# A change to a kernel

A Trainium2 kernel in raw Bass. Each change is traced through the code before it is run; then its result is given, and at the end why.

## The inputs

From the reference program:

~~~python
D_MODEL = 1024
BATCH = 1
SEQ = 512
DEPTH = 2
GRID_W = 64
Q_BLOCK = 128
NORM_EPS = 1e-6
ROPE_THETA = 10000.0
HY_D = 256
HY_ORDER = 2
HY_EMB = 33
HY_BANDS = (HY_EMB - 1) // 2
HY_FILTER_HIDDEN = 64
HY_DECAY_TARGET = 1e-2
HY_FAST_DECAY_PCT = 0.3
HY_SLOW_DECAY_PCT = 1.5
GQA_HEADS = 8
GQA_KV_HEADS = 2
GQA_HEAD_DIM = 64
MLA_HEADS = 4
MLA_Q_RANK = 256
MLA_KV_RANK = 128
MLA_NOPE_DIM = 64
MLA_ROPE_DIM = 32
MLA_V_DIM = 64
D_MIX = HY_D + GQA_HEADS * GQA_HEAD_DIM + MLA_HEADS * MLA_V_DIM
D_FF = 2816
IN_SPLITS = ((HY_ORDER + 1) * HY_D, GQA_HEADS * GQA_HEAD_DIM, GQA_KV_HEADS * GQA_HEAD_DIM,
             GQA_KV_HEADS * GQA_HEAD_DIM, MLA_Q_RANK, MLA_KV_RANK, MLA_ROPE_DIM)
D_IN = 1952
kernel_name = 'hybrid_hyena_gqa_mla_encoder'
F32 = jnp.float32
~~~

The reference program's inputs, by name, type and shape:

~~~text
x: float32 [1, 512, 1024]
mix_pre_norm: float32 [2, 1024]
w_in: float32 [2, 1024, 1952]
hy_conv_w: float32 [2, 3, 768]
hy_conv_b: float32 [2, 768]
hy_filt_w1: float32 [2, 33, 64]
hy_filt_b1: float32 [2, 64]
hy_filt_freq1: float32 [2, 64]
hy_filt_w2: float32 [2, 64, 64]
hy_filt_b2: float32 [2, 64]
hy_filt_freq2: float32 [2, 64]
hy_filt_w3: float32 [2, 64, 1024]
hy_skip: float32 [2, 2, 256]
gqa_q_norm: float32 [2, 64]
gqa_k_norm: float32 [2, 64]
mla_q_a_norm: float32 [2, 256]
mla_w_uq: float32 [2, 256, 384]
mla_kv_a_norm: float32 [2, 128]
mla_w_ukv: float32 [2, 128, 512]
hy_out_norm: float32 [2, 256]
gqa_out_norm: float32 [2, 512]
mla_out_norm: float32 [2, 256]
w_out: float32 [2, 1024, 1024]
mix_post_norm: float32 [2, 1024]
ffn_pre_norm: float32 [2, 1024]
w_up: float32 [2, 1024, 5632]
ffn_conv_w: float32 [2, 3, 5632]
ffn_conv_b: float32 [2, 5632]
w_down: float32 [2, 2816, 1024]
ffn_post_norm: float32 [2, 1024]
~~~

## The kernel

This version passes the check below. Parts that the changes do not touch are left out, as marked.

~~~python
from contextlib import ExitStack
import concourse.bass as bass
import numpy as np
from concourse import mybir
F32 = mybir.dt.float32
F32R = mybir.dt.float32r
ACT = mybir.ActivationFunctionType
ALU = mybir.AluOpType
AX = mybir.AxisListType
P = 128
DM, T, DEPTH = 1024, 512, 2
DC = DM // P
TC = T // P
GRID_W = 64
EPS = 1e-6
HD, HEMB, HHID = 256, 33, 64
GH, GKV, GD = 8, 2, 64
MH, MQR, MKVR, MN, MR, MV = 4, 256, 128, 64, 32, 64
MD = MN + MR
DFF = 2816
FC = DFF // P
D_IN = 3 * HD + GH * GD + 2 * GKV * GD + MQR + MKVR + MR
NF = T // 2
WIN = -(-D_IN // P)
# ... lines 25 to 30 left out
assert C_MKR == WIN - 1 and D_IN - C_MKR * P == MR
ITEM = 8
I_OUT = WIN
I_UP = I_OUT + DC
# ... lines 35 to 40 stand in the diff
for _name, _n in (("mix_pre", DC), ("hy_w", 18), ("hy_b", 6), ("skip", 4), ("mqa", 2), ("mkva", 1),
                  ("g_out", DC), ("mix_post", DC), ("ffn_pre", DC), ("ffn_post", DC), ("gq", 1), ("gk", 1)):
# ... lines 43 to 47 left out
PML = 3 * P
# ... lines 49 to 51 left out
class Chain:
    def __init__(self, eng, sem):
        self.eng, self.sem, self.n = eng, sem, 0
    def do(self, ins):
        ins.then_inc(self.sem, 1)
        self.n += 1
# ... lines 58 to 62 left out
def build(nc, a, out):
    ctx = ExitStack()
    with ctx:
        def sb(name, shape, dt=F32, scope=ctx):
            return scope.enter_context(nc.sbuf_tensor(name, shape, dt))
        def sem(name):
            return ctx.enter_context(nc.semaphore(name))
        xT = sb("xT", [P, DC, T])
        raw = sb("raw", [P, 2, ITEM * P])
        wh = sb("wh", [P, 2, ITEM * P], F32R)
        wl = sb("wl", [P, 2, ITEM * P], F32R)
        ident = sb("ident", [P, P])
# ... lines 75 to 77 left out
        perm_m = sb("perm_m", [MD, MD])
        rope = sb("rope", [P, 4, T])
        rbc = sb("rbc", [P, T])
        std = sb("std", [P, T])
        rr = sb("rr", [P, 2, T])
        sq = sb("sq", [P, 2, T])
        acc = sb("acc", [P, T])
        yt = sb("yt", [P, 2, T])
        pad = sb("pad", [P, 2, T + 2])
# ... lines 87 to 94 stand in the diff
        with ExitStack() as s:
            gh = sb("gh", [P, DC, T], F32R, s)
            gl = sb("gl", [P, DC, T], F32R, s)
        prob = sb("prob", [P, 2, TC, T])
# ... lines 99 to 104 stand in the diff
            fprod = sb("fprod", [P, T], F32, s)
        with ExitStack() as s:
            xio = sb("xio", [P, TC, DM], F32, s)
# ... lines 108 to 118 stand in the diff
        kb = sb("kb", [P, GKV, T], F32R)
        vg = sb("vg", [P, TC, 3 * GD])
        cq = sb("cq", [P, 2, T])
        ckv = sb("ckv", [P, T])
        kr = sb("kr", [P, T])
        with ExitStack() as s:
# ... lines 125 to 140 left out
        with ExitStack() as s:
            with ExitStack() as s2:
                q2 = sb("q2", [P, 2, T], F32R, s2)
                ckh = sb("ckh", [P, T], F32R, s2)
                ckl = sb("ckl", [P, T], F32R, s2)
                cqh = sb("cqh", [P, 2, T], F32R, s2)
                cql = sb("cql", [P, 2, T], F32R, s2)
                uqr = sb("uqr", [P, 2, MH * MD], F32, s2)
                uqh = sb("uqh", [P, 2, MH * MD], F32R, s2)
                uql = sb("uql", [P, 2, MH * MD], F32R, s2)
                ukr = sb("ukr", [P, T], F32, s2)
                ukh = sb("ukh", [P, T], F32R, s2)
                ukl = sb("ukl", [P, T], F32R, s2)
# ... lines 154 to 156 left out
            mv = sb("mv", [P, TC, 2, 3 * MV], F32, s)
            probT1 = sb("probT1", [P, TC, T], F32, s)
# ... lines 159 to 165 stand in the diff
                     "evac", "conv1", "conv_done", "nsq", "nstat", "nstd", "nrm", "nperm", "roped", "vtr", "vcopy",
                     "khi", "klo",
                     "f_mm", "f_arg", "f_sin", "fc_mm", "fc_done", "fd_mm", "fd_copy", "fd_done",
                     "ha_mm", "hu_copy", "he_mm", "ho_mm", "he_copy", "h_prod", "hc_mm", "h_done",
                     "q2hi", "q2lo", "s_tile", "nmax", "p_ready", "pt_tile", "pt_act", "pt_dve", "pv", "y_head",
                     "mhi", "mlo", "kr_copy", "b7_full", "b7_free",
# ... lines 172 to 179 left out
        def one(w, lay):
            return w[bass.ds(lay, 1)]
        GROUPS = [(uc, 0, 2, 0), (qf, 0, 4, 2), (cq, 0, 2, 6)]
# ... lines 183 to 186 left out
        assert len(B7) == 2 * GH
        HEADS = GH + MH
        @block.sync
# ... lines 190 to 195 stand in the diff
            x_quarter(0)
# ... lines 197 to 207 stand in the diff
                    (PM["hy_b"], 0, a["hy_conv_b"]), (PM["skip"], 0, a["hy_skip"].rearrange("l k n -> l (k n)")),
# ... lines 209 to 214 left out
            for row, tile, v in rows:
                sp.dma_start(stage[row:row + v.shape[1] // P, tile, :, :],
                             v.rearrange("l (k p) -> k l p", p=P)).then_inc(S["par_in"], 16)
            for n, m in (("gqa_q_norm", "gq"), ("gqa_k_norm", "gk")):
# ... lines 219 to 246 stand in the diff
                sp.dma_start(TF[:], a["c_tf"]).then_inc(S["tab_in"], 16)
                sp.dma_start(TI[:], a["c_ti"]).then_inc(S["tab_in"], 16)
                with sp.Fori(4, WIN - 3, 2) as i:
                    for j in range(2):
                        item(lay, i + j, w_in[bass.ds(lay, 1), :, :, bass.ds((i + j) * P, P)])
# ... lines 252 to 271 left out
                for i in range(2):
                    item(lay, ITEMS + i, w_in[DEPTH - 1:DEPTH, :, :, i * P:(i + 1) * P])
            res = out.rearrange("b (c p) d -> p (b c) d", p=P)
            for c in range(TC):
                sp.wait_ge(S["o_copy"], 2 * c + 2)
                sp.dma_start(res[:, c, :], xio[:, c, :]).then_inc(S["out_sem"], 16)
# ... lines 278 to 291 stand in the diff
                                        ALU.subtract).then_inc(S["lo_ready"], 1)
# ... lines 293 to 299 stand in the diff
            pool.sem_inc(S["x_new"], DC)
            with pool.Fori(0, DEPTH) as lay:
                with pool.Fori(2, I_OUT - 1, 2) as n:
                    for slot in range(2):
                        lo(lay * ITEMS + n + slot, slot)
# ... lines 305 to 331 left out
        def _(act):
            A = nc.scalar.activation
            def hi(lay, n, slot):
                g = lay * ITEMS + n
                act.wait_ge(S[f"raw{slot}"], lay * (8 * ITEMS) + n * 8 + (16 - 8 * slot))
                act.wait_ge(S["pe_item"], g + 1)
                A(wh[:, slot, :], raw[:, slot, :], ACT.Copy).then_inc(S["hi_ready"], 1)
# ... lines 339 to 346 left out
            def tables(name):
                nc.scalar.preload_act_table_set(name)
            def prep(q, off):
                for c in range(DC):
# ... lines 351 to 354 left out
                    A(sq[:, c % 2, :], xT[:, c, :], ACT.Square).then_inc(S["xsq"], 1)
                act.wait_ge(S["xsq_used"], q * DC + DC)
                inverse_root(rbc[:], std[:], ps[:, 1, :], DM).then_inc(S["rbc_ready"], 1)
            def ysquare(lay, b, m):
# ... lines 359 to 361 left out
                A(sq[:, m % 2, :], ps[:, m, :], ACT.Square).then_inc(S["ysq"], 1)
                if m < 2:
                    A(yt[:, m, :], ps[:, m, :], ACT.Copy).then_inc(S["ycopy"], 1)
# ... lines 365 to 390 stand in the diff
                col = lay * PML
                def par(name, i=0):
                    return pm[:, bass.ds(col + (PM[name] + i), 1)]
                def conv1(i):
                    act.wait_ge(S["evac"], lay * WIN + i + 1)
                    A(uc[:, i, :], pad[:, i % 2, 1:T + 1], ACT.Identity, scale=par("hy_w", 6 + i),
                      bias=par("hy_b", i)).then_inc(S["conv1"], 1)
                nsq_n = [0]
                def squares(i, src):
                    act.wait_ge(S["evac"], lay * WIN + i + 1)
# ... lines 401 to 426 left out
                def u_copy(o):
                    act.wait_ge(S["ha_mm"], lay * 2 + o + 1)
                    A(ut[:].rearrange("p (b c) d -> p b (c d)", b=2), ps[:, 4:6, :], ACT.Copy).then_inc(S["hu_copy"], 1)
# ... lines 430 to 433 left out
                for t in range(WIN + 2):
# ... lines 435 to 456 left out
                    if t == 5:
# ... lines 458 to 466 stand in the diff
                    if t == C_K + 4:
                        act.wait_ge(S["h_prod"], lay * 2 + 2)
                        act.wait_ge(S["mla_in"], lay * 32 + 32)
                        q_hi(0)
                        q_hi(1)
                        for dst, src in ((uqh, uqr), (ukh, ukr)):
                            A(dst[:], src[:], ACT.Copy).then_inc(S["mhi"], 1)
                    if t == WIN:
                        act.wait_ge(S["h_done"], lay * 2 + 2)
                        act.wait_ge(S["nrm"], lay * 7 + 6)
                        A(cqh[:], cq[:], ACT.Copy).then_inc(S["mhi"], 1)
                    if t == WIN + 1:
                        act.wait_ge(S["nrm"], lay * 7 + 7)
                        A(ckh[:], ckv[:], ACT.Copy).then_inc(S["mhi"], 1)
                gsq_n = [0]
                def group_squares(g):
                    src, c0, n, _ = GROUPS[g]
                    for c in range(n):
                        k = gsq_n[0]
                        gsq_n[0] += 1
                        if k >= 2:
                            act.wait_ge(S["gsq_used"], lay * DC + k - 1)
                        A(sq[:, k % 2, :], src[:, c, :], ACT.Square).then_inc(S["gsq"], 1)
                def group_root(g):
                    act.wait_ge(S["gstat"], lay * 3 + g + 1)
                    if g:
                        act.wait_ge(S["y_norm"], lay * DC + GROUPS[g][3])
                    inverse_root(rbc[:], std[:], ps[:, 7, :], GROUPS[g][2] * P).then_inc(S["gstd"], 1)
                    act.wait_ge(S["gstd"], lay * 3 + g + 1)
                def group_hi(g):
                    src, _, n, c0 = GROUPS[g]
                    for c in range(n):
                        act.wait_ge(S["y_norm"], lay * DC + c0 + c + 1)
                        A(yh[:, c0 + c, :], src[:, c, :], ACT.Copy).then_inc(S["ygh"], 1)
                def kr_copies():
                    act.wait_ge(S["roped"], lay * 6 + 6)
                    for hh in range(MH):
                        A(mkf[MN:MD, hh, :], kr[MN:MD, :], ACT.Copy).then_inc(S["kr_copy"], 1)
# ... lines 505 to 517 left out
                def denominators(h):
# ... lines 519 to 524 left out
                    inverse_root(rr[o_rows, h % 2, :], std[o_rows, :], ps[d_rows, 6, :], 1,
                                 bias=False).then_inc(S["head_inv"], 1)
                exps(0)
                for h in range(HEADS):
# ... lines 529 to 534 left out
                        denominators(h - 1)
# ... lines 536 to 551 stand in the diff
                group_squares(2)
                group_root(2)
                group_hi(2)
                for m in range(DC):
                    act.wait_ge(S["pe_item"], lay * ITEMS + I_OUT + m + 3)
# ... lines 557 to 562 left out
                with act.Fori(0, FC) as j:
                    r = lay * FC + j
                    def tap(k):
                        act.wait_ge(S["f_evac"], r * 2 + k + 3)
                        A(cv[:, k, :], pad[:, k, 1:T + 1], ACT.Identity,
                          scale=pm[:, bass.ds(col + j + (PM["ffn_w1"] + k * FC), 1)],
                          bias=pm[:, bass.ds(col + j + (PM["ffn_b"] + k * FC), 1)]).then_inc(S["f_conv1"], 1)
# ... lines 570 to 578 left out
                for m in range(DC):
# ... lines 580 to 582 left out
                    act.wait_ge(S["pe_item"], lay * ITEMS + I_DOWN + 3 * m + 2 + 3)
# ... lines 584 to 587 left out
            for c in range(TC):
                for b in range(2):
                    k = 2 * c + b
                    act.wait_ge(S["o_tr"], k + 1)
                    A(xio[:, c, b * T:(b + 1) * T], ps[:, 4 + k % 4, :], ACT.Copy).then_inc(S["o_copy"], 1)
# ... lines 593 to 604 stand in the diff
                    pe.wait_ge(S[f"x_in{c // 2}"], 16)
                if c >= 4:
                    pe.wait_ge(S["x_first"], c - 3)
                for t in range(TC):
# ... lines 609 to 620 stand in the diff
                if i >= 2:
# ... lines 622 to 629 stand in the diff
            def stat_post(lay, b):
                pe.wait_ge(S["ysq_used"], (lay * 2 + b) * DC + DC)
                pe.wait_ge(S["ycopy"], (lay * 2 + b) * 2 + 2)
                mm(ps[:, 0, :], ones[:], acc[:], start=True, stop=True).then_inc(S["stat_post"], 1)
            def tiles(lay, n, slot, bank, tile_n, rh, rl, k0, start, stop, cols=P, gate=None, ks=None):
                g = lay * ITEMS + n
                pe.wait_ge(S["hi_ready"], g + 1)
                pe.wait_ge(S["lo_ready"], g + 3)
# ... lines 638 to 648 left out
            with pe.Fori(0, DEPTH) as lay:
                def item(t):
                    if t >= 2:
                        pe.wait_ge(S["evac"], lay * WIN + t - 1)
                    cols = min(P, D_IN - t * P)
                    def gate(k):
                        if t == 0:
                            square_sum(lay * 2, k)
                            pe.wait_ge(S["gh_ready"], lay * 2 * DC + k + 1)
                            pe.wait_ge(S["gl_ready"], lay * 2 * DC + k + 1)
                    if t == 1:
                        pe.wait_ge(S["rbc_ready"], lay * 2 + 1)
                    tiles(lay, t, t % 2, t % 2, DC, gh, gl, 0, True, True, cols, gate)
# ... lines 662 to 673 stand in the diff
                        ins = mm(ps[:, b + d, :].rearrange("p (o n) -> p o n", o=2), h2[:, lo:lo + 2 * P - 1:2], w[:, d, :, :],
                                 start=True, stop=True)
                    ins.then_inc(S["fc_mm"], 1)
                def filt_spec(k):
                    b = 4 + 2 * (k % 2)
                    if k == 0:
                        pe.wait_ge(S["tab_in"], lay * 32 + 32)
# ... lines 681 to 683 left out
                    src = hsum if k < 2 else hdif
# ... lines 685 to 689 left out
                def h_turn(o):
                    if o == 0:
                        pe.wait_ge(S["fd_done"], lay * 4 + 4)
                        pe.wait_ge(S["conv_done"], lay * 6 + 2)
                    else:
                        pe.wait_ge(S["h_done"], lay * 2 + 1)
                    for j in range(4):
                        par_, c = divmod(j, 2)
                        for cc in range(2):
                            t0 = 2 * P * c + par_
                            at = (j % 2) * HD + cc * P
                            ins = nc.tensor.transpose(ps[:, 4 + j // 2, at:at + P], uc[:, cc, t0:t0 + 2 * P - 1:2], ident[:])
                    ins.then_inc(S["ha_mm"], 1)
# ... lines 703 to 711 left out
                def h_inverse(o):
                    pe.wait_ge(S["h_prod"], lay * 2 + o + 1)
                    for cc in range(2):
                        for par_ in range(2):
                            spec = fa if par_ == 0 else fb
                            for k in range(4):
                                ri, fc = divmod(k, 2)
                                lo = fc * HD + cc * P
                                ins = mm(ps[:, 6 + cc, par_ * NF:(par_ + 1) * NF], spec[:, ri, lo:lo + P],
                                         TI[:, par_, k, :], start=(k == 0), stop=(k == 3))
                    ins.then_inc(S["hc_mm"], 1)
# ... lines 723 to 729 left out
                def permute(k, src):
# ... lines 731 to 733 left out
                    mm(ps[:, 3, :], perm_g[:], src, start=True, stop=True).then_inc(S["nperm"], 1)
                item(0)
                for t in range(1, WIN + 2):
# ... lines 737 to 742 left out
                    if t == 5:
# ... lines 744 to 756 stand in the diff
                    if C_Q <= t - 1 <= C_K:
# ... lines 758 to 762 left out
                    if t == C_V + 2:
                        pe.wait_ge(S["evac"], lay * WIN + C_V + 1)
                        pe.wait_ge(S["roped"], lay * 6 + 5)
# ... lines 766 to 771 left out
                        stat(6, [1], ones, 7)
# ... lines 773 to 779 stand in the diff
                        pe.wait_ge(S["gstd"], lay * 3 + g)
                    else:
                        pe.wait_ge(S["b7_free"], lay * len(B7) + len(B7))
                    pe.wait_ge(S["gsq_used"], lay * DC + GROUPS[g][3] + n)
                    mm(ps[:, 7, :], ones[:], acc[:], start=True, stop=True).then_inc(S["gstat"], 1)
                def scores(h):
                    for qc in range(TC):
                        cols = slice(qc * P, (qc + 1) * P)
                        if h == 0:
                            if qc == 0:
                                pe.wait_ge(S["evac"], lay * WIN + WIN)
# ... lines 791 to 797 stand in the diff
                            if qc == 0:
# ... lines 799 to 806 left out
                        else:
# ... lines 808 to 810 left out
                            mm(ps[:, qc, :], mqf[0:MD, h - GH, cols], mkf[0:MD, h - GH, :], start=True, stop=True) \
                                .then_inc(S["s_tile"], 1)
                def bank7(k):
                    kind, i = B7[k]
# ... lines 815 to 821 stand in the diff
                        n, last = 0, 5
                        for c in range(2):
                            for w, x in ((uqh, cqh), (uqh, cql), (uql, cqh)):
                                ins = mm(ps[0:MD, 7, :], w[:, c, i * MD:(i + 1) * MD], x[:, c, :], start=(n == 0), stop=(n == last))
# ... lines 826 to 831 left out
                    else:
                        cols = slice(i * P, (i + 1) * P)
# ... lines 834 to 846 left out
                def values(h):
# ... lines 848 to 853 left out
                    pe.wait_ge(S["pt_act"], (lay * HEADS + h) * 2 + 2)
                    pe.wait_ge(S["pt_dve"], (lay * HEADS + h) * 2 + 2)
                    for sc in range(TC):
# ... lines 857 to 861 left out
                        ins = mm(ps[:, 6, :], v, probT[h % 2][:, sc, :], start=(sc == 0), stop=(sc == TC - 1))
# ... lines 863 to 870 stand in the diff
                        bank7(2 * h)
                    turn(h, (0, 1))
                    if h:
                        values(h - 1)
# ... lines 875 to 880 stand in the diff
                    pe.wait_ge(S["ygl"], lay * DC + k + 1)
                pe.wait_ge(S["p_ready"], (lay * HEADS + HEADS) * 4)
                ready = GROUPS[2][3]
                for m in range(2):
                    tiles(lay, I_OUT + m, m, m, DC, yh, yl, 0, True, True, gate=gate_out, ks=range(ready))
# ... lines 886 to 889 left out
                pe.wait_ge(S["y_head"], lay * HEADS + HEADS)
# ... lines 891 to 931 left out
        def _(dve):
            V = Chain(dve, dve_self)
            tt, ts, stt = nc.vector.tensor_tensor, nc.vector.tensor_scalar, nc.vector.scalar_tensor_tensor
            copy = nc.vector.tensor_copy
            def operand_lo(q, off, c):
                dve.wait_ge(S["gh_ready"], q * DC + c + 1)
                stt(out=gl[:, c, :], in0=xT[:, c, :], scalar=pm[:, bass.ds(off + c, 1)], in1=gh[:, c, :].bitcast(F32),
                    op0=ALU.mult, op1=ALU.subtract).then_inc(S["gl_ready"], 1)
            def ysum(lay, b, m):
                k = (lay * 2 + b) * DC + m
                dve.wait_ge(S["ysq"], k + 1)
                if m == 0:
                    copy(acc[:], sq[:, 0, :]).then_inc(S["ysq_used"], 1)
                else:
                    dve.wait_ge(S["ysq_used"], k)
# ... lines 947 to 962 stand in the diff
                V.do(ts(n, n, -MAGIC, None, ALU.add))
                V.join()
                for part in PI2:
                    V.do(stt(out=x, in0=n, scalar=-part, in1=x, op0=ALU.mult, op1=ALU.add))
# ... lines 967 to 988 stand in the diff
                    dve.wait_ge(S["pe_item"], lay * ITEMS + t + 3)
                    if 2 <= t < C_Q:
                        dve.wait_ge(S["conv_done"], lay * 6 + t - 1)
                    tt(dst, ps[0:rows, t % 2, :], rbc[0:rows, :], ALU.mult).then_inc(S["evac"], 1)
# ... lines 993 to 1029 left out
                def h_first(o):
                    dve.wait_ge(S["he_copy"], lay * 2 + o + 1)
                    dve.wait_ge(S["ho_mm"], lay * 2 + o + 1)
                    V.do(tt(fa[:], ebuf[:], ps[:, 4:6, :], ALU.add))
                    V.do(tt(fb[:], ebuf[:], ps[:, 4:6, :], ALU.subtract))
                    V.join()
                    times(fa, KP, o, ya)
                def h_second(o):
                    times(fb, KM, o, ebuf)
                    V.do(tt(fa[:], ya[:], ebuf[:], ALU.add))
                    tt(fb[:], ya[:], ebuf[:], ALU.subtract).then_inc(S["h_prod"], 1)
                    V.join()
                def h_gate(o):
                    dve.wait_ge(S["hc_mm"], lay * 2 + o + 1)
                    dve.wait_ge(S["conv_done"], lay * 6 + 4 + 2 * o)
                    for cc in range(2):
                        u = uc[:, cc, :].rearrange("p (n two) -> p two n", two=2)
                        y = ps[:, 6 + cc, :].rearrange("p (two n) -> p two n", two=2)
                        V.do(stt(out=u, in0=u, scalar=par("skip", 2 * o + cc), in1=y, op0=ALU.mult, op1=ALU.add))
                    V.join()
                    V.do(tt(uc[:, 0, :], uc[:, 0, :], uc[:, 2 + 2 * o, :], ALU.mult))
                    V.join()
                    tt(uc[:, 1, :], uc[:, 1, :], uc[:, 3 + 2 * o, :], ALU.mult).then_inc(S["h_done"], 1)
                    dve.wait_ge(S["h_done"], lay * 2 + o + 1)
# ... lines 1054 to 1063 left out
                def rotate(k, x, rows, table, bank=3):
                    dve.wait_ge(S["nperm"], lay * 6 + k + 1)
                    V.do(tt(yt[rows, 0, :], x, rope[rows, table, :], ALU.mult))
                    V.do(tt(yt[rows, 1, :], ps[rows, bank, :], rope[rows, table + 1, :], ALU.mult))
                    V.join()
                    tt(x, yt[rows, 0, :], yt[rows, 1, :], ALU.add).then_inc(S["roped"], 1)
                def klo():
                    for kv in range(GKV):
                        rows = slice(kv * GD, (kv + 1) * GD)
                        for half in range(2):
# ... lines 1074 to 1079 stand in the diff
                dve.wait_ge(S["rbc_ready"], lay * 2 + 1)
                for t in range(WIN + 2):
                    if t == 0:
                        evac(0, pad[:, 0, 1:T + 1])
# ... lines 1084 to 1108 left out
                    if t == C_V + 2:
# ... lines 1110 to 1112 left out
                        copy(vg[:, :, 2 * GD:3 * GD], v[:, :, GD:2 * GD]).then_inc(S["vcopy"], 1)
# ... lines 1114 to 1118 left out
                        spectrum(2 * (t - 2) + 1)
                    if t == 6:
# ... lines 1121 to 1141 stand in the diff
                        k = gsq_n[0]
                        gsq_n[0] += 1
                        dve.wait_ge(S["gsq"], lay * DC + k + 1)
                        if c == 0:
                            if g:
                                dve.wait_ge(S["gstat"], lay * 3 + g)
                            copy(acc[:], sq[:, k % 2, :]).then_inc(S["gsq_used"], 1)
                        else:
                            dve.wait_ge(S["gsq_used"], lay * DC + k)
                            tt(acc[:], acc[:], sq[:, k % 2, :], ALU.add).then_inc(S["gsq_used"], 1)
                def group_norm(g):
                    src, _, n, c0 = GROUPS[g]
                    dve.wait_ge(S["gstd"], lay * 3 + g + 1)
                    for c in range(n):
                        stt(out=src[:, c, :], in0=src[:, c, :], scalar=par("g_out", c0 + c), in1=rbc[:], op0=ALU.mult,
                            op1=ALU.mult).then_inc(S["y_norm"], 1)
                def group_lo(g):
                    src, _, n, c0 = GROUPS[g]
                    for c in range(n):
# ... lines 1161 to 1169 stand in the diff
                        dve.wait_ge(S["s_tile"], (lay * HEADS + h) * 4 + qc + 1)
                        V.do(nc.vector.reduce_max(nm[:, h % 2, qc:qc + 1], ps[:, qc, :], AX.X))
                    V.join()
                    ts(ns[:, h % 2, :], nm[:, h % 2, :], -scale, None, ALU.mult).then_inc(S["nmax"], 1)
                def pt_copy(h, sc):
                    dve.wait_ge(S["pt_tile"], (lay * HEADS + h) * 4 + sc + 1)
                    if h >= 2 and sc == 1:
                        dve.wait_ge(S["pv"], lay * HEADS + h - 1)
                    copy(probT[h % 2][:, sc, :], ps[:, 5, :]).then_inc(S["pt_dve"], 1)
# ... lines 1179 to 1195 left out
                def head_out(h):
# ... lines 1197 to 1199 left out
                    dst = qf[rows, h // 2, :] if h < GH else cq[rows, (h - GH) // 2, :]
# ... lines 1201 to 1203 left out
                    tt(dst, ps[o_rows, 6, :], rr[o_rows, h % 2, :], ALU.mult).then_inc(S["y_head"], 1)
                maxima(0)
                for h in range(HEADS):
# ... lines 1207 to 1212 left out
                        head_out(h - 1)
# ... lines 1214 to 1229 stand in the diff
                group_sum(2)
                group_norm(2)
                group_lo(2)
# ... lines 1233 to 1277 left out
def constants():
# ... lines 1279 to 1289 left out
    rows, cols = np.divmod(np.arange(T), GRID_W)
# ... lines 1291 to 1301 left out
    for i in range(2):
        at = MN + i * MR // 2
# ... lines 1304 to 1312 left out
    lo, hi = np.log(1e-2) / 1.5, np.log(1e-2) / 0.3
# ... lines 1314 to 1316 left out
    tiles = lambda x: x.reshape(2, P, 2, HD).transpose(1, 2, 0, 3).reshape(P, 4, HD)
# ... lines 1318 to 1345 left out
~~~

## The check

Each version is built for the chip and then run in the instruction-level simulator with its race detector on. The run must end, and the outputs must be finite and agree with the reference within bounds. A version can fail by a data race, a semaphore race, a deadlock, NaN or inf, wrong values, a read of memory that it has not written, or a refusal by the build. The simulator fills memory that was never written with NaN and refuses most reads of bytes that still belong to an earlier tile.

## Change 1, to the kernel above

~~~diff
--- before.py
+++ after.py
@@ -35,6 +35,7 @@
 I_DOWN = I_UP + 2 * FC
 DOWN_PARTS = [(k, min(ITEM, FC - k)) for k in range(0, FC, ITEM)]
 ITEMS = I_DOWN + DC * len(DOWN_PARTS)
+assert DEPTH == 2 and DEPTH * HHID == P
 assert I_OUT % 2 == 0 and I_UP % 2 == 0 and I_DOWN % 2 == 0 and ITEMS % 2 == 0
 PM = {}
 _at = 0
@@ -87,8 +88,7 @@
         cv = sb("cv", [P, 2, T])
         pm = sb("pm", [P, DEPTH * PML])
         h2 = sb("h2", [P, T + 4])
-        w3 = sb("w3", [P, 4 * HD])
-        hs = sb("hs", [HHID, DEPTH, T])
+        w3 = sb("w3", [P, DEPTH, 4 * HD])
         eps = sb("eps", [P, 1])
         nm = sb("nm", [P, 2, TC])
         ns = sb("ns", [P, 2, TC])
@@ -99,6 +99,8 @@
         probT0 = sb("probT0", [P, TC, T])
         mqf = sb("mqf", [P, MH, T])
         with ExitStack() as s:
+            tb = sb("tb", [P, DC, T], F32, s)
+        with ExitStack() as s:
             fh = sb("fh", [P, FC, T], F32R, s)
             fl = sb("fl", [P, FC, T], F32R, s)
             gact = sb("gact", [P, T], F32, s)
@@ -108,11 +110,11 @@
             pstage = sb("pstage", [P, 3 * DEPTH, P], F32, s)
             zT = sb("zT", [HEMB, T], F32, s)
             fw1 = sb("fw1", [HEMB, DEPTH, HHID], F32, s)
-            fw2 = sb("fw2", [HHID, DEPTH, HHID], F32, s)
-            fst = sb("fst", [4 * DEPTH, HHID], F32, s)
-            fbf = sb("fbf", [HHID, 4 * DEPTH], F32, s)
-            h1 = sb("h1", [HHID, DEPTH, T], F32, s)
-            arg = sb("arg", [HHID, DEPTH + 1, T], F32, s)
+            fw2 = sb("fw2", [P, P], F32, s)
+            fst = sb("fst", [4, P], F32, s)
+            fbf = sb("fbf", [P, 4], F32, s)
+            h1 = sb("h1", [P, T], F32, s)
+            arg = sb("arg", [P, 2, T], F32, s)
         uc = sb("uc", [P, 6, T])
         qf = sb("qf", [P, GH // 2, T])
         ka = sb("ka", [P, GKV, T], F32R)
@@ -159,7 +161,7 @@
         probT = [probT0, probT1]
         ps = ctx.enter_context(nc.psum_tensor("ps", [P, 8, T], F32))
         S = {}
-        for name in ("ident_in", "fconst_in", "const_in", "x_in0", "x_in1", "x_in2", "x_in3", "par_in", "h2_ok", "fst_tr", "filt_in", "tab_in", "mla_in", "raw0", "raw1", "out_sem",
+        for name in ("ident_in", "fconst_in", "const_in", "x_in0", "x_in1", "x_in2", "x_in3", "par_in", "fst_tr", "raw_ok", "fw2_in", "w3_in", "filt_in", "tab_in", "mla_in", "raw0", "raw1", "out_sem",
                      "hi_ready", "lo_ready", "pe_item", "x_tr", "x_first", "par_tr", "par_ok", "const_ok",
                      "gh_ready", "gl_ready", "xsq", "xsq_used", "rbc_ready", "t_ready", "act_self", "act_marks", "head_inv",
                      "ysq", "ysq_used", "ycopy", "stat_post", "rms_post", "x_new",
@@ -190,6 +192,17 @@
         def _(sp):
             tok = a["x"].rearrange("b (c p) d -> p (b c) d", p=P)
             sp.dma_start(ident[:], a["c_ident"]).then_inc(S["ident_in"], 16)
+            w_in = a["w_in"].rearrange("l (c p) n -> l p c n", p=P)
+            w_out = a["w_out"].rearrange("l (c p) n -> l p c n", p=P)
+            w_up = a["w_up"].rearrange("l (c p) n -> l p c n", p=P)
+            w_down = a["w_down"].rearrange("l (c p) n -> l p c n", p=P)
+            def item(lay, n, src, tiles=ITEM, cols=P):
+                slot = item.slot
+                item.slot = 1 - slot
+                sp.wait_ge(S["lo_ready"], lay * ITEMS + n + 1)
+                dst = raw[:, slot, :].rearrange("p (c n) -> p c n", n=P)[:, 0:tiles, 0:cols]
+                sp.dma_start(dst, src.rearrange("o p c n -> (o p) c n")).then_inc(S[f"raw{slot}"], 16)
+            item.slot = 0
             def x_quarter(i):
                 cols = slice(i * DM // 4, (i + 1) * DM // 4)
                 sp.dma_start(xio[:, :, cols], tok[:, :, cols]).then_inc(S[f"x_in{i}"], 16)
@@ -197,11 +210,15 @@
             sp.dma_start(zT[:], a["c_z"]).then_inc(S["fconst_in"], 16)
             sp.dma_start(fw1[:], a["hy_filt_w1"].rearrange("l k n -> k l n")).then_inc(S["fconst_in"], 16)
             for i, n in enumerate(("hy_filt_b1", "hy_filt_freq1", "hy_filt_b2", "hy_filt_freq2")):
-                sp.dma_start(fst[i * DEPTH:(i + 1) * DEPTH, :], a[n]).then_inc(S["fconst_in"], 16)
+                sp.dma_start(fst[i:i + 1, :], a[n].rearrange("(o l) n -> o (l n)", o=1)).then_inc(S["fconst_in"], 16)
             x_quarter(1)
-            sp.dma_start(fw2[:], a["hy_filt_w2"].rearrange("l k n -> k l n")).then_inc(S["fconst_in"], 16)
             x_quarter(2)
+            item(0, 0, w_in[0:1, :, :, 0:P])
             x_quarter(3)
+            sp.wait_ge(S["const_ok"], 1)
+            for l in range(DEPTH):
+                at = slice(l * HHID, (l + 1) * HHID)
+                sp.dma_start(fw2[at, at], a["hy_filt_w2"][l]).then_inc(S["fw2_in"], 16)
             stage = pstage[:].rearrange("p (l t) n -> p t l n", t=3)
             g0 = PM["g_out"]
             rows = [(PM["mix_pre"], 0, a["mix_pre_norm"]), (PM["hy_w"], 0, a["hy_conv_w"].rearrange("l k n -> l (k n)")),
@@ -219,28 +236,17 @@
                 for half in range(2):
                     sp.dma_start(stage[PM[m]:PM[m] + 1, 0, :, half * GD:(half + 1) * GD],
                                  a[n].rearrange("(o l) n -> o l n", o=1)).then_inc(S["par_in"], 16)
-            w_in = a["w_in"].rearrange("l (c p) n -> l p c n", p=P)
-            w_out = a["w_out"].rearrange("l (c p) n -> l p c n", p=P)
-            w_up = a["w_up"].rearrange("l (c p) n -> l p c n", p=P)
-            w_down = a["w_down"].rearrange("l (c p) n -> l p c n", p=P)
-            def item(lay, n, src, tiles=ITEM, cols=P):
-                slot = item.slot
-                item.slot = 1 - slot
-                sp.wait_ge(S["lo_ready"], lay * ITEMS + n + 1)
-                dst = raw[:, slot, :].rearrange("p (c n) -> p c n", n=P)[:, 0:tiles, 0:cols]
-                sp.dma_start(dst, src.rearrange("o p c n -> (o p) c n")).then_inc(S[f"raw{slot}"], 16)
-            item.slot = 0
-            for i in range(2):
-                item(0, i, w_in[0:1, :, :, i * P:(i + 1) * P])
+            item(0, 1, w_in[0:1, :, :, P:2 * P])
+            for l in range(DEPTH):
+                for lo in range(0, 4 * HD, T):
+                    sp.dma_start(w3[l * HHID:(l + 1) * HHID, l, lo:lo + T], a["hy_filt_w3"][l][:, lo:lo + T]
+                                 ).then_inc(S["w3_in"], 16)
             for dst, src in ((b64, "c_b64"), (perm_g, "c_perm_g"), (perm_m, "c_perm_m"), (rope, "c_rope")):
                 sp.dma_start(dst[:], a[src]).then_inc(S["const_in"], 16)
             sp.wait_ge(S["par_ok"], 3 * DEPTH)
-            sp.wait_ge(S["f_sin"], 2 * DEPTH)
+            sp.wait_ge(S["f_sin"], 2)
             with sp.Fori(0, DEPTH) as lay:
                 sp.wait_ge(S["x_new"], lay * 2 * DC + DC)
-                for lo in range(0, 4 * HD, T):
-                    sp.dma_start(w3[0:HHID, lo:lo + T], one(a["hy_filt_w3"], lay).rearrange("o k n -> (o k) n")[:, lo:lo + T]
-                                 ).then_inc(S["filt_in"], 16)
                 sp.dma_start(win[:], a["c_win"]).then_inc(S["filt_in"], 16)
                 for i in range(2, 4):
                     item(lay, i, w_in[bass.ds(lay, 1), :, :, i * P:(i + 1) * P])
@@ -278,14 +284,15 @@
             sp.wait_ge(S["out_sem"], 16 * TC)
         @block.gpsimd
         def _(pool):
+            nc.gpsimd.memset(raw[:], 0.0).then_inc(S["raw_ok"], 1)
+            pool.wait_ge(S["raw_ok"], 1)
+            pool.sem_inc(S["lo_ready"], 2)
             nc.gpsimd.memset(ones[:], 1.0)
             nc.gpsimd.memset(eps[:], EPS)
             nc.gpsimd.memset(h2[:], 0.0)
+            nc.gpsimd.memset(fw2[:], 0.0)
             nc.gpsimd.memset(w3[:], 0.0)
-            nc.gpsimd.memset(pad[:], 0.0)
-            nc.gpsimd.memset(raw[:], 0.0).then_inc(S["const_ok"], 1)
-            pool.wait_ge(S["const_ok"], 1)
-            pool.sem_inc(S["lo_ready"], 2)
+            nc.gpsimd.memset(pad[:], 0.0).then_inc(S["const_ok"], 1)
             def lo(g, slot):
                 pool.wait_ge(S["hi_ready"], g + 1)
                 nc.gpsimd.tensor_tensor(wl[:, slot, :], raw[:, slot, :], wh[:, slot, :].bitcast(F32),
@@ -293,7 +300,7 @@
             def add(lay, b):
                 for c in range(DC):
                     pool.wait_ge(S["t_ready"], (lay * 2 + b) * DC + c + 1)
-                    nc.gpsimd.tensor_tensor(xT[:, c, :], xT[:, c, :], cv[:, c % 2, :], ALU.add).then_inc(S["x_new"], 1)
+                    nc.gpsimd.tensor_tensor(xT[:, c, :], xT[:, c, :], tb[:, c, :], ALU.add).then_inc(S["x_new"], 1)
             lo(0, 0)
             lo(1, 1)
             pool.wait_ge(S["x_first"], DC)
@@ -365,26 +372,26 @@
             def post(lay, b):
                 act.wait_ge(S["stat_post"], lay * 2 + b + 1)
                 inverse_root(rr[:, 0, :], std[:], ps[:, 0, :], DM).then_inc(S["rms_post"], 1)
-            def sines(i):
-                k, l = divmod(i, DEPTH)
-                act.wait_ge(S["f_arg"], i + 1)
-                A((h1 if k == 0 else hs)[:, l, :], arg[:, l, :], ACT.Sin).then_inc(S["f_sin"], 1)
+            def sines(k):
+                act.wait_ge(S["f_arg"], k + 1)
+                A(h1[:] if k == 0 else h2[:, 1:T + 1], arg[:, 0, :], ACT.Sin).then_inc(S["f_sin"], 1)
             for c in range(DC):
                 act.wait_ge(S["x_tr"], c + 1)
                 A(xT[:, c, :], ps[:, c % 4, :], ACT.Copy).then_inc(S["x_first"], 1)
-                if c in (1, 2):
-                    sines(c - 1)
+                if c == 1:
+                    sines(0)
+            act.wait_ge(S["const_ok"], 1)
+            sines(1)
+            act.wait_ge(S["pe_item"], 2)
+            tables("natural_log_exp_and_others")
+            hi(0, 0, 0)
             for i in range(3 * DEPTH):
                 act.wait_ge(S["par_tr"], i + 1)
                 n = PM_ROWS[i % 3]
                 A(pm[:, i * P:i * P + n], ps[:, 4 + i % 2, 0:n], ACT.Copy).then_inc(S["par_ok"], 1)
-                if i < DEPTH:
-                    sines(DEPTH + i)
             act.wait_ge(S["x_first"], DC)
             act.wait_ge(S["par_ok"], 3 * DEPTH)
             act.wait_ge(S["const_ok"], 1)
-            tables("natural_log_exp_and_others")
-            hi(0, 0, 0)
             hi(0, 1, 1)
             with act.Fori(0, DEPTH) as lay:
                 C.restart()
@@ -458,9 +465,9 @@
                         u_copy(0)
                     if t == 6:
                         e_copy(0)
+                    if t == 9:
+                        u_copy(1)
                     if t == 10:
-                        u_copy(1)
-                    if t == 11:
                         e_copy(1)
                     if t == C_K + 3:
                         khi()
@@ -536,16 +543,16 @@
                     pt_copy(h, 2)
                     if h == 1:
                         kr_copies()
+                    if h == GH - 1:
+                        group_squares(0)
                     if h == GH:
-                        group_squares(0)
-                    if h == GH + 1:
+                        group_root(0)
                         act.wait_ge(S["y_head"], lay * HEADS + GH)
                         group_squares(1)
-                        group_root(0)
-                    if h == GH + 2:
+                    if h == GH + 1:
                         group_root(1)
                         group_hi(0)
-                    if h == GH + 3:
+                    if h == GH + 2:
                         group_hi(1)
                 denominators(HEADS - 1)
                 act.wait_ge(S["y_head"], lay * HEADS + HEADS)
@@ -593,12 +600,10 @@
         @block.tensor
         def _(pe):
             mm = nc.tensor.matmul
-            def filt_layer(i):
-                k, l = divmod(i, DEPTH)
-                if k:
-                    pe.wait_ge(S["f_sin"], i - DEPTH + 1)
-                w, x = (fw1[:, l, :], zT[:]) if k == 0 else (fw2[:, l, :], h1[:, l, :])
-                mm(ps[0:HHID, 6 + l, :], w, x, start=True, stop=True).then_inc(S["f_mm"], 1)
+            def filt_layer(k):
+                w, x = (fw1[:].rearrange("k l n -> k (l n)"), zT[:]) if k == 0 else (fw2[:], h1[:])
+                mm(ps[:, 6, :], w, x, start=True, stop=True).then_inc(S["f_mm"], 1)
+            pe.sem_inc(S["pe_item"], 2)
             pe.wait_ge(S["ident_in"], 16)
             for c in range(DC):
                 if c % 2 == 0:
@@ -609,12 +614,12 @@
                     ins = nc.tensor.transpose(ps[:, c % 4, t * P:(t + 1) * P], xio[:, t, c * P:(c + 1) * P], ident[:])
                 ins.then_inc(S["x_tr"], 1)
                 if c == 1:
-                    pe.wait_ge(S["fconst_in"], 16 * 7)
-                    nc.tensor.transpose(ps[0:HHID, 5, 0:4 * DEPTH], fst[:], ident[0:4 * DEPTH, 0:4 * DEPTH])                         .then_inc(S["fst_tr"], 1)
-                    for i in range(DEPTH):
-                        filt_layer(i)
-            for i in range(DEPTH, 2 * DEPTH):
-                filt_layer(i)
+                    pe.wait_ge(S["fconst_in"], 16 * 6)
+                    nc.tensor.transpose(ps[:, 5, 0:4], fst[:], ident[0:4, 0:4]).then_inc(S["fst_tr"], 1)
+                    filt_layer(0)
+            pe.wait_ge(S["fw2_in"], 16 * DEPTH)
+            pe.wait_ge(S["f_sin"], 1)
+            filt_layer(1)
             pe.wait_ge(S["par_in"], 16 * 20)
             for i in range(3 * DEPTH):
                 n = PM_ROWS[i % 3]
@@ -622,8 +627,9 @@
                     pe.wait_ge(S["par_ok"], i - 1)
                 nc.tensor.transpose(ps[:, 4 + i % 2, 0:n], pstage[0:n, i, :], ident[0:n, 0:n]).then_inc(S["par_tr"], 1)
             pe.wait_ge(S["const_in"], 16 * 4)
+            pe.wait_ge(S["w3_in"], 16 * 2 * DEPTH)
+            pe.wait_ge(S["f_sin"], 2)
             pe.wait_ge(S["const_ok"], 1)
-            pe.sem_inc(S["pe_item"], 2)
             def square_sum(q, k):
                 pe.wait_ge(S["xsq"], q * DC + k + 1)
                 mm(ps[:, 1, :], ones[:], sq[:, k % 2, :], start=(k == 0), stop=(k == DC - 1)).then_inc(S["xsq_used"], 1)
@@ -662,12 +668,11 @@
                 def filt_taps(j):
                     par_, c = divmod(j, 2)
                     if j == 0:
-                        pe.wait_ge(S["h2_ok"], lay + 1)
-                        pe.wait_ge(S["filt_in"], lay * 48 + 48)
+                        pe.wait_ge(S["filt_in"], lay * 16 + 16)
                     if j >= 2:
                         pe.wait_ge(S["fc_done"], lay * 4 + j - 1)
                     b = 4 + 2 * (j % 2)
-                    w = w3[:].rearrange("k (o d n) -> k d o n", o=2, d=2)
+                    w = w3[:, bass.ds(lay, 1), :].rearrange("k l (o d n) -> k d (l o) n", o=2, d=2)
                     t0 = 2 * P * c + par_
                     for d in range(2):
                         lo = t0 + 1 - d
@@ -744,13 +749,13 @@
                         h_turn(0)
                     if t == 6:
                         h_forward(0)
+                    if t == 8:
+                        h_inverse(0)
                     if t == 9:
-                        h_inverse(0)
+                        h_turn(1)
                     if t == 10:
-                        h_turn(1)
-                    if t == 11:
                         h_forward(1)
-                    if t == 14:
+                    if t == 13:
                         h_inverse(1)
                     if t < WIN:
                         item(t)
@@ -773,7 +778,8 @@
                     if t == WIN:
                         pe.wait_ge(S["evac"], lay * WIN + WIN)
                         pe.wait_ge(S["vcopy"], lay + 1)
-                        mm(ps[0:MD, 3, :], perm_m[:], kr[0:MD, :], start=True, stop=True).then_inc(S["nperm"], 1)
+                        pe.wait_ge(S["h_done"], lay * 2 + 2)
+                        mm(ps[0:MD, 7, :], perm_m[:], kr[0:MD, :], start=True, stop=True).then_inc(S["nperm"], 1)
                 def group(g):
                     n = GROUPS[g][2]
                     if g:
@@ -791,7 +797,7 @@
                             if qc == 2:
                                 pe.wait_ge(S["nstd"], lay * 7 + 7)
                             if qc == 3:
-                                pe.wait_ge(S["roped"], lay * 6 + 6)
+                                pe.wait_ge(S["vcopy"], lay + 1)
                         else:
                             pe.wait_ge(S["p_ready"], (lay * HEADS + h - 1) * 4 + qc + 1)
                         if h < GH:
@@ -815,7 +821,7 @@
                     if k:
                         pe.wait_ge(S["b7_free"], lay * len(B7) + k)
                     else:
-                        pe.wait_ge(S["h_done"], lay * 2 + 2)
+                        pe.wait_ge(S["roped"], lay * 6 + 6)
                         pe.wait_ge(S["mhi"], lay * 4 + 4)
                         pe.wait_ge(S["mlo"], lay * 4 + 4)
                     if kind == "q":
@@ -863,8 +869,6 @@
                     ins.then_inc(S["pv"], 1)
                 scores(0)
                 for h in range(HEADS):
-                    if h in (GH + 1, GH + 2):
-                        group(h - GH - 1)
                     if h + 1 < HEADS:
                         scores(h + 1)
                     if h < GH:
@@ -875,6 +879,8 @@
                     turn(h, (2, 3))
                     if h < GH:
                         bank7(2 * h + 1)
+                    if h in (GH, GH + 1):
+                        group(h - GH)
                 values(HEADS - 1)
                 def gate_out(k):
                     pe.wait_ge(S["ygh"], lay * DC + k + 1)
@@ -947,16 +953,12 @@
                     tt(acc[:], acc[:], sq[:, m % 2, :], ALU.add).then_inc(S["ysq_used"], 1)
             def step(lay, b, gain, c):
                 y = yt[:, c, :] if c < 2 else ps[:, c, :]
-                if c >= 2:
-                    dve.wait_ge(S["x_new"], (lay * 2 + b + 1) * DC + c - 1)
-                stt(out=cv[:, c % 2, :], in0=y, scalar=pm[:, bass.ds(lay * PML + (gain + c), 1)], in1=rr[:, 0, :],
+                stt(out=tb[:, c, :], in0=y, scalar=pm[:, bass.ds(lay * PML + (gain + c), 1)], in1=rr[:, 0, :],
                     op0=ALU.mult, op1=ALU.mult).then_inc(S["t_ready"], 1)
-            def sine_arg(i):
-                k, l = divmod(i, DEPTH)
-                dve.wait_ge(S["f_mm"], i + 1)
-                bias = lambda n, l: fbf[:, n * DEPTH + l:n * DEPTH + l + 1]
-                x, n = arg[:, l, :], arg[:, DEPTH, :]
-                V.do(ts(x, ps[0:HHID, 6 + l, :], bias(2 * k, l), bias(2 * k + 1, l), ALU.add, ALU.mult))
+            def sine_arg(k):
+                dve.wait_ge(S["f_mm"], k + 1)
+                x, n = arg[:, 0, :], arg[:, 1, :]
+                V.do(ts(x, ps[:, 6, :], fbf[:, 2 * k:2 * k + 1], fbf[:, 2 * k + 1:2 * k + 2], ALU.add, ALU.mult))
                 V.join()
                 V.do(ts(n, x, 1.0 / (2 * np.pi), MAGIC, ALU.mult, ALU.add))
                 V.join()
@@ -967,22 +969,21 @@
                     V.join()
                 ts(x, x, PI, -PI, ALU.min, ALU.max).then_inc(S["f_arg"], 1)
             dve.wait_ge(S["fst_tr"], 1)
-            V.do(copy(fbf[:], ps[0:HHID, 5, 0:4 * DEPTH]))
+            V.do(copy(fbf[:], ps[:, 5, 0:4]))
             V.join()
-            for i in range(2 * DEPTH):
-                sine_arg(i)
+            for k in range(2):
+                sine_arg(k)
             dve.wait_ge(S["x_first"], DC)
             dve.wait_ge(S["par_ok"], 3 * DEPTH)
             dve.wait_ge(S["const_ok"], 1)
             dve.wait_ge(S["const_in"], 16 * 4)
-            dve.wait_ge(S["f_sin"], 2 * DEPTH)
+            dve.wait_ge(S["f_sin"], 2)
             dve.sem_inc(S["f_evac"], 2)
             with dve.Fori(0, DEPTH) as lay:
                 V.restart()
                 col = lay * PML
                 def par(name, i=0, rows=slice(0, P)):
                     return pm[rows, bass.ds(col + (PM[name] + i), 1)]
-                copy(h2[0:HHID, 1:T + 1], hs[:, bass.ds(lay, 1), :].rearrange("k o n -> k (o n)")).then_inc(S["h2_ok"], 1)
                 V.do(nc.vector.memset(kr[0:MN, :], 0.0))
                 V.do(nc.vector.memset(vg[:, :, GD:2 * GD], 1.0))
                 def evac(t, dst, rows=P):
@@ -1074,6 +1075,10 @@
                             dve.wait_ge(S["khi"], lay * 4 + 2 * kv + 2)
                             tt(kb[half * GD:(half + 1) * GD, kv, :], cv[rows, 0, :], ka[rows, kv, :].bitcast(F32),
                                ALU.subtract).then_inc(S["klo"], 1)
+                def mla_lo(k):
+                    dst, src, hi_ = ((uql, uqr, uqh), (ukl, ukr, ukh), (cql, cq, cqh), (ckl, ckv, ckh))[k]
+                    dve.wait_ge(S["mhi"], lay * 4 + k + 1)
+                    tt(dst[:], src[:], hi_[:].bitcast(F32), ALU.subtract).then_inc(S["mlo"], 1)
                 everything = slice(0, P)
                 for c in range(DC):
                     operand_lo(lay * 2, col + PM["mix_pre"], c)
@@ -1121,21 +1126,27 @@
                         h_first(0)
                     if t == 7:
                         h_second(0)
-                    if t == 8:
                         h_gate(0)
+                    if t == 10:
+                        h_first(1)
                     if t == 11:
-                        h_first(1)
+                        h_second(1)
                     if t == 12:
-                        h_second(1)
+                        h_gate(1)
                     if t == 13:
                         klo()
-                        h_gate(1)
+                    if t == 14:
+                        mla_lo(0)
+                        mla_lo(1)
                     if t == C_MQ + 2:
                         norm(5, [(cq[:, 0, :], par("mqa", 0)), (cq[:, 1, :], par("mqa", 1))])
                     if t == C_MKV + 1:
                         norm(6, [(ckv[:], par("mkva"))])
                     if t == WIN:
-                        rotate(5, kr[MN:MD, :], slice(MN, MD), 2)
+                        mla_lo(2)
+                    if t == WIN + 1:
+                        mla_lo(3)
+                        rotate(5, kr[MN:MD, :], slice(MN, MD), 2, bank=7)
                 gsq_n = [0]
                 def group_sum(g):
                     for c in range(GROUPS[g][2]):
@@ -1161,9 +1172,6 @@
                         dve.wait_ge(S["ygh"], lay * DC + c0 + c + 1)
                         tt(yl[:, c0 + c, :], src[:, c, :], yh[:, c0 + c, :].bitcast(F32), ALU.subtract).then_inc(S["ygl"], 1)
                 V.do(nc.vector.memset(mv[:, :, :, MV:2 * MV], 1.0))
-                for k, (dst, src, hi_) in enumerate(((uql, uqr, uqh), (ukl, ukr, ukh), (cql, cq, cqh), (ckl, ckv, ckh))):
-                    dve.wait_ge(S["mhi"], lay * 4 + k + 1)
-                    tt(dst[:], src[:], hi_[:].bitcast(F32), ALU.subtract).then_inc(S["mlo"], 1)
                 def maxima(h):
                     scale = GD ** -0.5 if h < GH else MD ** -0.5
                     for qc in range(TC):
@@ -1214,16 +1222,17 @@
                     pt_copy(h, 3)
                     if h < GH:
                         bank7(2 * h + 1)
+                    if h == GH - 1:
+                        group_sum(0)
                     if h == GH:
-                        group_sum(0)
+                        group_sum(1)
                     if h == GH + 1:
-                        group_sum(1)
+                        group_norm(0)
                     if h == GH + 2:
                         dve.wait_ge(S["y_head"], lay * HEADS + GH)
-                        group_norm(0)
                         group_norm(1)
+                        group_lo(0)
                     if h == GH + 3:
-                        group_lo(0)
                         group_lo(1)
                 head_out(HEADS - 1)
                 dve.wait_ge(S["y_head"], lay * HEADS + HEADS)
~~~

### Trace

1. Hunks in order. An assert. `w3` becomes `[P, DEPTH, 4*HD]` and `hs` goes. `tb` joins in its own scope before `fh`. Filter staging tiles become 128 rows wide. Semaphores: `h2_ok` out; `raw_ok`, `fw2_in`, `w3_in` in. SP: `item` moves up, block loads of `fw2` and `w3`, `filt_in` drops to one DMA per layer. Pool: memset order, `add` reads `tb`. ACT: two wide sines, `hi(0,0,0)` earlier, `u_copy(1)`/`e_copy(1)` one trip earlier, group work one head earlier. PE: wide filter layers, early `pe_item` increment, Hyena one trip earlier, kr permute to bank 7, groups moved. DVE: `step` writes `tb`, wide `sine_arg`, `mla_lo` inside the loop, group work moved.

2. Space. `w3` grows 4096 bytes per partition and `hs` gave back 4096. `tb` is 8·2048 = 16384 bytes in a scope that `fh` (45056) overlays. The staging scope shrinks. Nothing grows.

3. Whose bytes does `tb` share? It starts where `fh`, `xio` and `uc` start. `uc` is 12288 bytes and `qf` follows, so `tb` covers `uc` and `qf[:, 0:2]`; `ka` begins at 20480, beyond it.
   - b = 0: `step` runs after `rms_post`, hence after every output-projection tile. Those needed `ygh` and `ygl`, so the reads of `uc` and `qf` are over.
   - FFN: `fh` overwrites `tb` only after the second norm, which needs the x of all eight chunks, so Pool has read `tb`.
   - b = 1: `stat_post` follows the down tiles, which read `fh`.
   - Layer 1: `conv1` into `uc` follows an `evac` that needs `rbc_ready`, again after all chunks.
   - End: `xio[:, 0, 0:512]` is exactly `tb[:, 0]`. Its transposes need x chunks 0 to 3, so Pool's read of chunk 0 is past; the second half needs chunks 4 to 7.

4. `step` loses its wait on `x_new`. That wait protected the two `cv` slots; each of the eight chunks now has its own `tb` plane, and Pool reads plane c after `t_ready` c+1. The next use of `tb` is ordered by step 3.

5. Filter setup. `fconst_in`: zT, fw1 and four `fst` rows make 6·16 = 96, the PE wait. `fst` is [4, 128], its transpose [128, 4]; columns 0 to 3 are b1, freq1, b2, freq2, and `sine_arg(k)` takes 2k and 2k+1. Layer 0 multiplies `fw1` as [33, 128]. Is the off-diagonal of `fw2` unwritten? Pool memsets `fw2`; SP waits `const_ok` before the two block loads; PE waits `fw2_in` 32. Pool's in-order cores mean that the completion of the later `pad` memset covers the earlier memsets.

6. Reuse of bank 6 and `arg`: `filt_layer(1)` waits `f_sin` 1, which follows `f_arg` 1, so DVE has read bank 6 and ACT has read `arg`. DVE's second pass waits `f_mm` 2, behind the same. Bank 5 is reused by the parameter transposes after `fbf` has been copied.

7. `h2` and `w3`. ACT waits `const_ok` before `h2[:, 1:T+1]`. Rows 0–63 hold layer 0 and 64–127 layer 1; `w3[:, lay]` is nonzero only in its own 64 rows, zero elsewhere by memset, so the contraction over 128 selects the layer. `w3_in`: four DMAs, 64, equal to `16 * 2 * DEPTH`. The view's l step 1024 equals 2·512, so `(l o)` merges. PE also waits `f_sin` 2, so dropping `h2_ok` loses nothing.

8. `filt_in` is now 16 per layer and the printed PE wait is `lay * 16 + 16`. Any other wait on it is in omitted lines and is not guessed at.

9. Startup deadlock? SP's `item(0,0)` needs `lo_ready` 1; Pool gives 2 after `raw_ok`. ACT's `hi(0,0,0)` needs `raw0` 16 and `pe_item` 1; PE adds 2 first. SP's `const_ok` depends only on Pool memsets. `item(0,1)` takes slot 1 with `lo_ready` 2. PE at c = 4..7 needs `x_first` 1..4. ACT stops at c = 1 for `sines(0)`, which needs PE's c = 1 work and DVE only. No cycle. The extra `pe_item` 2 wait is met by the initial increment, since a later item needs this `hi`.

10. Hyena order. DVE at t = 7 does `h_second(0)` then waits `hc_mm` 1; PE runs `h_inverse(0)` at t = 8 before `item(8)`. PE's `item(7)` needs `evac` count 6, done by DVE trip 5. The same one-trip lag stood before at 8 and 9. `h_done` 1 lets `h_turn(1)` run at 9, beside `u_copy(1)` at 9; forward, `e_copy(1)`, `h_first(1)` at 10; second at 11; gate at 12 with inverse at 13. The gate's `conv_done` 6 precedes, as the window tiles 0–5 are long past. The norm and permute lines in this range are partly omitted; the printed lag suggests no new cycle.

11. `mla_lo`. DVE t = 14 waits `mhi` 1 and 2, issued by ACT at `C_K + 4` = 14 behind `h_prod` 2 and `mla_in`. Could `uql` overwrite operands of the inverse transform? DVE's gate at 12 already waited `hc_mm` 2. `mla_lo(2)` at 16 needs `mhi` 3, behind `h_done` 2 and `nrm` 6; `mla_lo(3)` at 17 needs `nrm` 7, norm 6 being at 15. The loop has trips 0 to 17.

12. Bank 7 for kr. The permute waits `h_done` 2, so DVE's read of banks 6 and 7 is past. `rotate(..., bank=7)` reads it after `nperm` 6, and the first `bank7` item waits `roped` 6. PE itself had passed `h_done`. Scores in bank 3 now need `vcopy`, the last printed bank 3 reader.

13. Groups, with GH = 8. `group_squares(0)` and `group_sum(0)` at h = 7. PE `group(0)` at the end of h = 8 needs `b7_free` 16 and `gsq_used` 2. ACT h = 8: root 0 on `gstat` 1, then `y_head` 8 (DVE `head_out(7)`, same trip, earlier), then squares 1. DVE `group_sum(1)` waits `gstat` 1 before reusing `acc`. PE `group(1)` at end of h = 9 needs `gstd` 1 and `gsq_used` 6. DVE h = 9 norm 0; ACT root 1 waits `y_norm` 2 before rewriting `rbc`. Then `group_hi(0)` at 9; norm 1 and lo 0 at 10; `group_hi(1)` at 10; lo 1 at 11. `scores(h + 1)` and the exponentials precede these in each trip, so none waits on a later trip.

14. Weighing: no fault found in the printed lines. The riskiest new access is `tb` over live `uc`, `qf` and `fh`, closed by the `stat_post`/`rms_post` chain before `step` and the full `x_new` count after `add`. Remaining doubt lies in omitted lines: another `filt_in` wait (a hang) or a norm wait in the moved Hyena trips. The forecast is a pass.

Verdict before the run: it passes the check (chance of passing: 77 in 100).

### Result

The version failed with a data race.

~~~text
RaceCondition: Single-core race (core 0)
WRITE(std) without proper synchronization with prior op READ(std) which is Activation instruction #183, but this WRITE is only synchronized with Activation instructions through #182.
Prior Instruction I-1341 : ACT Activation wait:S[act_self]>=16 out=[dt.float32@rr_set+66048:[[1024, 64], [1, 512]]] in=[dt.float32@std_set+32768:[[512, 64], [1, 512]], 0, -1, 0] func=ActivationFunctionType.Exp  update:S[head_inv]++1
Current Instruction I-1351 : ACT Activation wait:S[gstat]>=R[Activation_tmp_1348] out=[dt.float32@std_set:[[512, 128], [1, 512]]] in=[dt.float32@ps_set+3584:[[4096, 128], [1, 512]], dt.float32@eps_set:[[1, 128], [1, 1]], 0.00390625, 0] func=ActivationFunctionType.Ln  update:S[act_self]++1
~~~

## Trying a fix

The offset 66048 is 64·1024 + 512, so I-1341 fills `rr` slot 1 from partition 64; it raises `head_inv`, so it is the Exp of `denominators` for an odd head. I-1351 reads bank 7 (3584 = 7·512) with scale 1/256, the Ln of `group_root` for two chunks. Group 2 follows the wait for all heads, so this is `group_root(0)` at `h == GH`, behind `denominators(7)`. The moved call stands above `act.wait_ge(S["y_head"], lay * HEADS + GH)`; `gstat` says nothing of that Exp. Formerly that wait and `group_squares(1)` came first. A repair must make the Exp's completion known before `std` is rewritten. `head_out(7)` reads `rr`, likely after a `head_inv` wait, so the existing wait serves if moved up. `group_root(1)` is covered by `y_norm`, behind `head_out(8)`.

~~~diff
--- before.py
+++ after.py
@@ -547,6 +547,6 @@
                         group_squares(0)
                     if h == GH:
+                        act.wait_ge(S["y_head"], lay * HEADS + GH)
                         group_root(0)
-                        act.wait_ge(S["y_head"], lay * HEADS + GH)
                         group_squares(1)
                     if h == GH + 1:
~~~

With `y_head` at 8, `head_out(7)` has finished and so has the Exp that fed its `rr`; the Ln may then rewrite `std`. No count or space changes. `head_out(7)` stands in DVE's trip 8 before `group_sum(1)` and needs nothing from `group_root(0)`, so no cycle arises. The remaining risk is a second fault later in the trips or in layer 1, such as a moved group access or `tb`, which the first stop hid. Chance of passing: 82 in 100.

The patched version passed the check.

The pass confirms that `std` was the only fault the check met. The patch cures it: `y_head` 8 comes after the Exp, through a `head_inv` wait in left-out lines of `head_out` that the first text calls likely and the forecast takes as given. It orders slightly more than needed, giving up the overlap of root 0 with `head_out(7)`. It was not run on a chip. The printed code shows no second place to mend.

## Why change 1 failed

The rule, from the message and the code: even on one engine, the checker wants a semaphore path from the last read of `std` to its rewrite.

Chip: unclear. The Trainium skill calls ScalarE's queue strict FIFO (TensorE: Matmul & The Clock Gate) and has back-to-back ACTIVATEs overlap by about 93 ns (ScalarE: Activation LUTs); `pt_copy(h, 2)` stands between. Harm looks unlikely.

The trace in hindsight. Step 13 lists the order and the counts rightly but falls short: "root 0 on `gstat` 1, then `y_head` 8" was checked only for waits that might never be met. Nobody asked who had last read `std` before `inverse_root(rbc[:], std[:], ...)` rewrites it; step 14's pass rested on that. Step 14 is also wrong that the remaining doubt lies in omitted lines: `denominators(h - 1)`, its passing of `std` to `inverse_root` and the moved `group_root(0)` are all printed.

The removed order carried the protection. Before the change `group_squares(1)` preceded `group_root(0)` at `GH + 1`. Its last two squares wait `gsq_used` 3 and 4, which DVE gives in `group_sum(1)` of trip 9, after `head_out(8)`. That call reads `rr`, so it very likely waits `head_inv` 9. The move put root 0 ahead of those waits; the patched version puts the `y_head` wait in front again, which suffices for the earlier trip.

The print shows `denominators` passing `std` and signalling `head_inv`, and `group_root` ending with its own `gstd` wait, a sign that such an Exp is otherwise unjoined.

To carry over. When a block is moved ahead of others on the same engine, list the last reader of every scratch tile it rewrites (here `std`) and find the semaphore path from that read's completion; the waits it jumped over may have supplied it indirectly.
